# A change to a kernel

A Trainium2 kernel in raw Bass. Each change is traced through the code before it is run; then its result is given, and at the end why.

## The inputs

From the reference program:

~~~python
D_MODEL = 1024
BATCH = 1
SEQ = 256
DEPTH = 2
N_MIXERS = 2
N_HEADS = 16
HEAD_DIM = D_MODEL // N_HEADS
BLOCK_Q = 128
POOL_WINDOWS = (2, 4, 8, 16)
N_POOL_GROUPS = len(POOL_WINDOWS)
POOL_GROUP = D_MODEL // N_POOL_GROUPS
D_FF = 2816
PLE_DIM = 256
EPS = 1e-6
CHUNK = 64
Q_BLOCK = 128
ROPE_THETA = 10000.0
LN_EPS = 1e-5
RMS_EPS = 1e-6
DN_ALPHA = (2 * DEPTH) ** 0.25
DN_BETA = (8 * DEPTH) ** -0.25
N_MLA = (DEPTH + 1) // 2
N_DSA = DEPTH // 2
MLA_HEADS = 8
MLA_NOPE = 128
MLA_ROPE = 64
MLA_V = 128
MLA_Q_RANK = 384
MLA_KV_RANK = 256
MLA_IN = MLA_Q_RANK + MLA_KV_RANK + MLA_ROPE
DSA_HEADS = 8
DSA_HEAD_DIM = D_MODEL // DSA_HEADS
IDX_HEADS = 8
IDX_DIM = 64
DSA_TOPK_MAX = 256
DSA_HD = DSA_HEADS * DSA_HEAD_DIM
DSA_IN = 3 * DSA_HD + IDX_HEADS * IDX_DIM + IDX_DIM + IDX_HEADS
PEER_HEADS = 8
PEER_NKEYS = 128
PEER_EXPERTS = PEER_NKEYS * PEER_NKEYS
PEER_QDIM = 256
PEER_TOPK = 16
PEER_TOK_BLOCK = 128
_drawn_inputs = setup_inputs
def setup_inputs(seed=0):
    out = dict(first_inputs(seed))
    for name, value in second_inputs(seed + 1).items():
        if name != "x":
            out[name + "_2"] = value
    return out
def setup_inputs(seed=0):
    import zlib
    import numpy as np
    out = dict(_drawn_inputs(seed))
    spreads = {}
    factors = {'q_norm': 3.008,
     'k_norm': 3.19,
     'norm_ple': 3.528,
     'mla_q_norm_2': 8.0,
     'mla_kv_norm_2': 8.0}
    for name, (base, spread) in spreads.items():
        noise = np.random.default_rng([zlib.crc32(name.encode()), seed]).standard_normal(out[name].shape)
        drawn = base * np.exp(spread * noise) if base else spread * noise
        out[name] = __import__('jax').numpy.asarray(drawn.astype(out[name].dtype))
    for name, factor in factors.items():
        out[name] = (out[name] * factor).astype(out[name].dtype)
    return out
~~~

## The kernel

This version passes the check below. Parts that the changes do not touch are left out, as marked.

~~~python
import numpy as np
from contextlib import ExitStack, contextmanager
import concourse.bass as bass
from concourse import mybir
F32 = mybir.dt.float32
F32R = mybir.dt.float32r
U32 = mybir.dt.uint32
ALU = mybir.AluOpType
ACT = mybir.ActivationFunctionType
AX_X = mybir.AxisListType.X
P = 128
D = 1024
T = 256
TB = T // P
HALVES = 2
PARTS = TB * HALVES
KD = D // P
# ... lines 18 to 28 left out
NK = 128
K16 = 16
UNIT = 1024
RAW, SPLIT = 6, 4
# ... lines 33 to 39 left out
IDENT, IOTA, HALF, ONE, QG, KG, G_MLA = 0, 128, 256, 257, 258, 259, 260
G_NORM = 265
# ... lines 42 to 49 left out
A_XN, A_SQ = 28672, 30720
# ... lines 51 to 79 left out
    at = 0
    for part, count in unit_plan():
# ... lines 82 to 92 left out
    for at in FFN_AT:
# ... lines 94 to 99 left out
PER_FFN = sum(RELAY_PLAN)
# ... lines 101 to 114 left out
    at = 0
# ... lines 116 to 133 left out
class Tally:
    def __init__(self, eng, start=()):
        self.eng, self.at, self.step, self.i = eng, dict(start), {}, None
    def value(self, sem):
        v = self.at.get(sem.name, 0)
        return v if self.i is None else v + self.step.get(sem.name, 0) * self.i
    def after(self, sem, n=1):
        self.at[sem.name] = self.at.get(sem.name, 0) + n
        return self.value(sem)
    skip = after
    @contextmanager
    def loop(self, turns, steps):
        base = dict(self.at)
        self.step = {s.name: n for s, n in steps}
        with self.eng.Fori(0, turns) as i:
            self.i = i
            yield i
        for name in set(self.at) | set(self.step):
            grew = self.at.get(name, 0) - base.get(name, 0)
            assert grew == self.step.get(name, 0), (name, grew, self.step.get(name, 0))
            self.at[name] = base.get(name, 0) + grew * turns
        self.i, self.step = None, {}
def program(nc, stream, x_in_dram, consts, stickc, poolc, scalec, ropec, lnc, subkeys, out):
    with ExitStack() as ctx:
# ... lines 158 to 168 left out
        act_hi, act_lo = act_both[:, 0], act_both[:, 1]
# ... lines 170 to 175 left out
        def sem(name):
            return ctx.enter_context(nc.semaphore(name))
# ... lines 178 to 180 left out
        small = sb("small", [P, 96])
# ... lines 182 to 186 left out
        ps = ctx.enter_context(nc.psum_tensor("ps", [P, 8, 512], F32))
# ... lines 188 to 191 left out
        x_in = [sem(f"x_in{b}") for b in range(TB)]
        consts_in, stick_in, pool_in, rope_in, ln_in, subkeys_in = (
# ... lines 194 to 199 stand in the diff
        stat_ready = sem("stat_ready")
        mean_ready = sem("mean_ready")
        part_done = sem("part_done")
        var_ready = sem("var_ready")
        rstd_ready = sem("rstd_ready")
        scale_ready = sem("scale_ready")
        rows_ready = sem("rows_ready")
# ... lines 207 to 212 left out
        sum_ready = sem("sum_ready")
        silu_done = sem("silu_done")
        h_ready = sem("h_ready")
# ... lines 216 to 265 left out
        ident = cst[:, IDENT:IDENT + P]
        iota = cst[:, IOTA:IOTA + P]
        def area(at, n):
            return arena[:, at:at + n]
        def tok(at, n):
            return area(at, TB * n).rearrange("p (b n) -> p b n", b=TB)
        def blk(at, n, w=T):
            return area(at, n * w).rearrange("p (k t) -> p k t", k=n)
        def acc(s, n=D):
            return ps[:, 4 * s:4 * s + 4, :].rearrange("p (b h) c -> p b (h c)", b=TB)[:, :, 0:n]
        sq = tok(A_SQ, D)
        xT = blk(A_XN, KD)
# ... lines 278 to 283 stand in the diff
        keep = arena[:, :].rearrange("p (c t) -> p c t", t=T)
        stay, logw = blk(A_STAY, HEADS, PAIR), blk(A_LOGW, HEADS, PAIR)
# ... lines 286 to 289 left out
        neg_tri, neg_ones = area(A_TERMS, P), area(A_TERMS + P, P)
        neg_mask = area(A_TERMS + 2 * P, P)
# ... lines 292 to 299 left out
        QUERY_SLOTS = RAW + SPLIT + 2
# ... lines 301 to 311 left out
        gate_cells = nc.dram_tensor("gate_cells", [NK * NK * T, 1], F32)
        token = sb("token", [P, TB])
        cell, experts = hot[:, 0, :].bitcast(U32), hot[:, 1, :]
        both_rows = nc.dram_tensor("both_rows", [NK * NK, 2 * D], F32)
# ... lines 316 to 318 left out
        def half(h):
            return slice(D // HALVES * h, D // HALVES * h + D // HALVES)
# ... lines 321 to 327 left out
        def _(sp):
            for b in range(TB):
                sp.dma_start(x[:, b, :], x_in_dram[P * b:P * b + P, :]).then_inc(x_in[b], 16)
# ... lines 331 to 359 left out
            sp.wait_ge(x_ready, PARTS * 4 * DEPTH + TB * 2 * DEPTH)
# ... lines 361 to 363 left out
        def _(pool):
            t = Tally(pool)
            pool.wait_ge(consts_in, 16)
            def power(src, dst, n, ready=rstd_ready):
                pool.wait_ge(var_ready, t.after(var_ready))
                pool.tensor_tensor(small[:, dst:dst + n], small[:, src:src + n],
                                   cst[:, HALF:HALF + 1].broadcast_to([P, n]), ALU.pow).then_inc(ready, 1)
            def norm(ready=rstd_ready):
                for b in range(TB):
                    power(b, 16 + b, 1, ready)
            def x_changed(n=PARTS):
                pool.wait_ge(x_ready, t.after(x_ready, n))
            def relay(f):
                first = f * PER_FFN
                def load(n):
                    s = (first + n) % RELAY_IN
                    if n >= RELAY_IN:
                        pool.wait_ge(relay_turned, first + n - RELAY_IN + 1)
                    pool.dma_start(area(A_RELAY_IN + UNIT * s, UNIT),
                                   stream[DOWN_1 + first + n]).then_inc(relay_in[s], 16)
                for n in range(RELAY_IN):
                    load(n)
                for n in range(PER_FFN):
                    s = (first + n) % RELAY_OUT
                    pool.wait_ge(relay_turned, first + n + 1)
                    for a in range(4):
                        rows = both_rows[P * (first + n):P * (first + n) + P, T * a:T * a + T]
# ... lines 391 to 413 left out
            def load_gates(copies):
                rows = gate_cells.rearrange("(c i t) o -> c i (t o)", c=NK, i=NK)
                for b in range(TB):
                    pool.wait_ge(scattered[b], 16 * PICKS // TB)
                for c in range(NK):
                    if c >= GATE_RING:
                        pool.wait_ge(weighted, c - GATE_RING + 1)
                    pool.dma_start(hot[:, c % GATE_RING, :], rows[c]).then_inc(gates_in[c % GATE_RING], 16)
# ... lines 422 to 442 left out
            for i in range(DEPTH):
# ... lines 444 to 448 left out
                if i == 0:
                    pool.dma_start(area(A_STICKC, STICK_COLS), stickc).then_inc(stick_in, 16)
                else:
                    pool.dma_start(area(A_POOLC, 2048), poolc).then_inc(pool_in, 16)
                    pool.dma_start(area(A_SCALE, D), scalec).then_inc(pool_in, 16)
# ... lines 454 to 464 left out
            for i in range(DEPTH):
                at = M_ROPE if i == 0 else S_ROPE
                pool.dma_start(area(at, ROPE_COLS), ropec).then_inc(rope_in, 16)
# ... lines 468 to 475 left out
                pool.dma_start(area(E_SK, 2048), subkeys[i]).then_inc(subkeys_in, 16)
# ... lines 477 to 486 left out
                norm()
                x_changed(TB)
        @block.scalar
        def _(act):
            t = Tally(act, {unit_used.name: -SPLIT})
# ... lines 492 to 495 left out
            def split(n=1):
                for _ in range(n):
                    u = units[0]
                    units[0] += 1
                    act.wait_ge(landed[u % RAW], t.after(landed[u % RAW], 16))
                    free = t.after(unit_used)
                    if u >= SPLIT:
                        act.wait_ge(unit_used, free)
# ... lines 504 to 527 stand in the diff
                for b in range(4):
                    act.wait_ge(turned, t.after(turned))
                    for k in (2 * b, 2 * b + 1):
# ... lines 531 to 534 left out
                    act.activation(act_hi[:, 2 * b:2 * b + 2, :], xT[:, 2 * b:2 * b + 2, :],
                                   ACT.Copy).then_inc(turned_hi, 1)
# ... lines 537 to 544 left out
            def keep_turned(dst, banks, gain=1.0):
                for n, b in enumerate(banks):
                    act.wait_ge(turned, t.after(turned))
                    act.activation(dst[:, 512 * n:512 * n + 512], ps[:, b, :], ACT.Copy,
                                   scale=gain).then_inc(turned_kept, 1)
            def product_done():
                act.wait_ge(unit_used, t.value(unit_used))
            def keep_acc(dst, s, n=D, func=ACT.Copy, roots=0):
# ... lines 553 to 555 left out
                for b in range(TB):
                    scale = small[:, 16 + b:17 + b] if roots else 1.0
                    ins = act.activation(dst[:, b, :], acc(s, n)[:, b, :], func, scale=scale)
                ins.then_inc(acc_kept, 1)
# ... lines 560 to 591 stand in the diff
                def weights_of(p):
                    act.wait_ge(c_done, p + 1)
                    act.activation(logw[:, 2 * p:2 * p + 2, :], logit(p), ACT.Exp).then_inc(w_exp, 1)
                def output_high(p):
                    act.wait_ge(o_done, t.after(o_done))
                    act.activation(act_hi[:, p, :].rearrange("p (b q) -> p b q", b=TB), mixed(p),
                                   ACT.Copy).then_inc(o_hi, 1)
# ... lines 599 to 615 left out
            def heads_high(k, bank):
                act.wait_ge(o_done, t.after(o_done))
                act.activation(act_hi[:, k, :], ps[:, bank, 0:T], ACT.Copy).then_inc(o_hi, 1)
            def attention(sm_at, pt_at):
                sm, pT = blk(sm_at, H2, PAIR), blk(pt_at, H2, PAIR)
                for n in range(H2 + 2):
                    if n < H2:
                        act.wait_ge(max_ready, t.after(max_ready))
                        for b, (lo, hi) in enumerate(((0, P), (P, PAIR))):
                            ins = act.activation(sm[:, n, lo:hi], sm[:, n, lo:hi], ACT.Exp,
                                                 bias=stats[:, 2 * n + b:2 * n + b + 1],
                                                 accum_out=stats[:, 16 + 2 * n + b:17 + 2 * n + b])
                        ins.then_inc(e_done, 1)
                    if 1 <= n <= H2:
                        act.wait_ge(p_turned, t.after(p_turned))
                        act.activation(pT[:, n - 1, :], ps[:, 4 + (n - 1) % 2, 0:PAIR], ACT.Copy).then_inc(p_kept, 1)
                    if n >= 2:
                        heads_high(n - 2, 6 + n % 2)
            def layer_norm():
                for b in range(TB):
                    act.wait_ge(mean_ready, t.after(mean_ready))
                    act.activation(sq[:, b, :], x[:, b, :], ACT.Square,
                                   bias=small[:, 12 + b:13 + b],
                                   accum_out=small[:, 4 + b:5 + b]).then_inc(stat_ready, 1)
            def exp_gates(n, at):
                act.wait_ge(best_ready, t.after(best_ready))
                e = gates[:, at:at + K16]
                act.activation(e, e, ACT.Exp, bias=stats[:, n:n + 1],
                               accum_out=stats[:, 16 + n:17 + n]).then_inc(gates_exp, 1)
            def keep_query(u, used):
                act.wait_ge(unit_used, used + u + 1)
                act.activation(area(E_Q + T * u, T), ps[:, 4 + u % 2, 0:T], ACT.Copy).then_inc(query_kept, 1)
            def keep_scores(h):
                act.wait_ge(scores_done, t.after(scores_done))
                act.activation(area(E_S + 512 * h, 512), ps[:, 6 + h % 2, :], ACT.Copy).then_inc(score_kept, 1)
            def gathered():
# ... lines 652 to 684 left out
                for g in range(PAIRED_GROUPS, len(GROUPS)):
                    gelu(g)
                    if g == PAIRED_GROUPS:
# ... lines 688 to 694 stand in the diff
                    split(KD)
                    relayed(2 * i)
# ... lines 697 to 699 left out
                    keep_turned(area(A_QT, 2048), range(4), cst[:, QG:QG + 1])
                    split(KEY_TURN + 1)
                    keep_turned(area(A_KT, 2048), range(4), cst[:, KG:KG + 1])
# ... lines 703 to 707 left out
                else:
                    split(KD)
# ... lines 710 to 716 stand in the diff
                split(KD)
                relayed(2 * i + 1)
                product_done()
                act.wait_ge(scale_ready, TB * (2 * i + 2))
                for b in range(TB):
                    act.activation(sigma[:, b, :], acc(0)[:, b, :], ACT.Sigmoid,
                                   scale=small[:, 16 + b:17 + b]).then_inc(sigma_ready, 1)
            t.skip(x_ready, PARTS)
            for i in range(DEPTH):
                if i == 0:
                    turned_high()
# ... lines 728 to 730 left out
                if i == 0:
# ... lines 732 to 734 left out
                    for b in range(TB):
                        ins = act.activation(c_tok[:, b, :], acc(0, 704)[:, b, :], ACT.Copy)
                    ins.then_inc(acc_kept, 1)
                    act.wait_ge(acc_kept, KEPT_MLA)
                    for c, (lo, hi) in enumerate(((0, Q_RANK), (Q_RANK, Q_RANK + KV_RANK))):
                        for b in range(TB):
                            ins = act.activation(sq[:, b, lo:hi], c_tok[:, b, lo:hi], ACT.Square,
                                                 accum_out=small[:, 8 + 2 * c + b:9 + 2 * c + b])
                    ins.then_inc(stat_ready, 1)
# ... lines 744 to 770 left out
                else:
# ... lines 772 to 784 left out
                    act.activation(area(S_KIT, T), ps[:, 2, 0:T], ACT.Copy).then_inc(turned_kept, 1)
# ... lines 786 to 833 left out
                def chunk_high(c):
                    act.wait_ge(weighted, c + 1)
                    act.activation(act_hi[:, c % RING, :], keep[:, c, :], ACT.Copy).then_inc(eh_hi, 1)
# ... lines 837 to 845 left out
        def _(dve):
# ... lines 847 to 852 left out
            def split(n=1):
                for _ in range(n):
                    u = units[0]
                    units[0] += 1
                    dve.wait_ge(hi_done, t.after(hi_done))
                    dve.tensor_tensor(w_lo[:, u % RAW, :], raw[:, u % RAW, :],
                                      w_hi[:, u % SPLIT, :].bitcast(F32), ALU.subtract).then_inc(lo_done, 1)
            def product_done(pending=0):
                dve.wait_ge(unit_used, t.at[hi_done.name] + pending - SPLIT)
            def inverse_root(b, squares, eps):
# ... lines 863 to 879 stand in the diff
                                                act_hi[:, k, :].bitcast(F32), ALU.mult, ALU.subtract)
            def turned_ln():
                for b in range(4):
                    dve.wait_ge(turned_hi, t.after(turned_hi))
                    dve.tensor_tensor(act_lo[:, 2 * b:2 * b + 2, :], xT[:, 2 * b:2 * b + 2, :],
                                      act_hi[:, 2 * b:2 * b + 2, :].bitcast(F32), ALU.subtract).then_inc(act_ready, 1)
            def variance(b):
                dve.wait_ge(stat_ready, t.after(stat_ready, HALVES))
                at = 8 + HALVES * b
# ... lines 889 to 918 stand in the diff
                def relay(n):
                    dve.wait_ge(relay_in[n % RELAY_IN], 16 * (n // RELAY_IN + 1))
                    if n >= RELAY_OUT:
                        dve.wait_ge(relay_out[n % RELAY_OUT], 64 * (n // RELAY_OUT))
                    dve.transpose(area(A_RELAY_OUT + UNIT * (n % RELAY_OUT), UNIT)
                                  .rearrange("p (c k s) -> p c k s", c=4, k=KD),
                                  area(A_RELAY_IN + UNIT * (n % RELAY_IN), UNIT)
                                  .rearrange("p (k c r) -> p c k r", k=KD, c=4)).then_inc(relay_turned, 1)
                def relays(c):
# ... lines 928 to 938 stand in the diff
                    dve.tensor_tensor(prod[:, s, :], silu[:, s, :], gate_up_sum[:, s, T:2 * T],
                                      ALU.mult).then_inc(h_ready, 1)
                    if not last:
                        split()
                    dve.wait_ge(h_hi_ready, t.after(h_hi_ready))
# ... lines 944 to 958 stand in the diff
                flat = rows.rearrange("p b n -> p (b n)")
                sqf = sq.rearrange("p b n -> p (b n)")
                step(dve.tensor_tensor(sqf, flat, flat, ALU.mult))
                split()
                step(dve.tensor_reduce(small[:, 32:64], sqf.rearrange("p (h d) -> p h d", d=HD), AX_X, ALU.add))
                dve.tensor_scalar(small[:, 32:64], small[:, 32:64], scale, eps, ALU.mult,
                                  ALU.add).then_inc(var_ready, 1)
                split(4)
                dve.wait_ge(rstd_ready, t.after(rstd_ready))
                heads = flat.rearrange("p (h d) -> p h d", d=HD)
                dve.tensor_tensor(heads, heads, small[:, 64:96].unsqueeze(2).broadcast_to([P, 32, HD]),
                                  ALU.mult).then_inc(rows_ready, 1)
                split(KD - 5)
            def heads_low(k, bank):
                dve.wait_ge(o_hi, t.after(o_hi))
                dve.tensor_tensor(act_lo[:, k, :], ps[:, bank, 0:T], act_hi[:, k, :].bitcast(F32),
                                  ALU.subtract).then_inc(act_ready, 1)
            def stick_terms():
# ... lines 977 to 980 left out
                dve.tensor_scalar(neg_ones, area(A_STICKC + PAIR + P, P), -1.0, None, ALU.mult).then_inc(terms_ready, 1)
# ... lines 982 to 1055 left out
            def residual(b, h, c):
                step(dve.scalar_tensor_tensor(x[:, b, c], x[:, b, c], ALPHA, acc(0)[:, b, c], ALU.mult, ALU.add,
                                              accum_out=small[:, 8 + HALVES * b + h:9 + HALVES * b + h]))
            def mean(b):
                at = 8 + HALVES * b
                step(dve.tensor_tensor(small[:, at:at + 1], small[:, at:at + 1], small[:, at + 1:at + 2], ALU.add))
                dve.tensor_scalar(small[:, 12 + b:13 + b], small[:, at:at + 1], -1.0 / D, None,
                                  ALU.mult).then_inc(mean_ready, 1)
            def layer_norm(rows=False, pending=1):
# ... lines 1065 to 1071 stand in the diff
                dve.wait_ge(mean_ready, t.after(mean_ready, TB))
                for b in range(TB):
                    dve.wait_ge(stat_ready, t.after(stat_ready))
                    inverse_root(b, small[:, 4 + b:5 + b], LN_EPS)
                    for h in range(HALVES):
                        dve.tensor_scalar(x[:, b, half(h)], x[:, b, half(h)], small[:, 12 + b:13 + b],
                                          small[:, 16 + b:17 + b], ALU.add, ALU.mult).then_inc(rows_ready, 1)
            def finish_block(b, loaded, value):
                dve.wait_ge(loaded, value)
                xb = x[:, b, :]
                step(dve.tensor_tensor(xb, xb, ln_g, ALU.mult))
                dve.tensor_tensor(xb, xb, ln_b, ALU.add).then_inc(x_ready, 1)
            def finish_x():
                t.after(ln_in, 16)
                for b in range(TB):
                    finish_block(b, ln_in, t.value(ln_in))
# ... lines 1088 to 1094 stand in the diff
                    split(KD)
                    stick_terms()
                    head_norm(q_tok, 1.0, HD * EPS)
                    head_norm(k_tok, 1.0 / HD, EPS)
                    t.skip(acc_kept)
                    stick_breaking()
                    split(KD - 1)
                    for n in range(PARTS):
                        b, c = part(n, 1)
                        dve.tensor_tensor(x[:, b, c], acc(0)[:, b, c], x[:, b, c], ALU.add).then_inc(x_ready, 1)
                else:
                    split(KD)
                    t.skip(acc_kept)
                    turned_low()
                    dve.wait_ge(pool_in, t.after(pool_in, 32))
                    for n in range(PARTS):
# ... lines 1111 to 1122 stand in the diff
                    dve.tensor_tensor(x[:, b, c], sq[:, b, c], x[:, b, c], ALU.add).then_inc(x_ready, 1)
            for i in range(DEPTH):
                if i == 0:
                    turned_low()
# ... lines 1127 to 1131 left out
                if i == 0:
# ... lines 1133 to 1142 left out
                    dve.wait_ge(stat_ready, t.after(stat_ready))
# ... lines 1144 to 1146 left out
                    dve.wait_ge(rstd_ready, t.after(rstd_ready))
# ... lines 1148 to 1151 left out
                    ins.then_inc(rows_ready, 1)
# ... lines 1153 to 1159 left out
                    rope(heads_of(M_ROT, H2, ROPE), heads_of(M_QR, H2, ROPE), heads_of(M_RA, H2, ROPE),
                         heads_of(M_RB, H2, ROPE), tables, 32).then_inc(rows_ready, 1)
# ... lines 1162 to 1166 left out
                else:
# ... lines 1168 to 1179 left out
                    dve.tensor_copy(kid[:, :, IDX:P], kid[:, :, 0:IDX]).then_inc(rows_ready, 1)
                    split(KD)
                    dve.wait_ge(acc_kept, t.after(acc_kept))
                    rope(heads_of(S_QROT, H2, P), heads_of(A_Q, H2, P), heads_of(S_RA, H2, P),
                         heads_of(S_RB, H2, P), wide, 64).then_inc(rows_ready, 1)
# ... lines 1185 to 1206 left out
                    rope(heads_of(S_KROT, H2, P), heads_of(A_K, H2, P), heads_of(S_RA, H2, P),
                         heads_of(S_RB, H2, P), wide, 64).then_inc(rows_ready, 1)
# ... lines 1209 to 1287 left out
                def decode(n):
# ... lines 1289 to 1291 left out
                    for f in range(2):
                        half = eq[:, K16 * f:K16 * f + K16, :]
# ... lines 1294 to 1310 left out
                def merge(n, half):
                    mine, h, b = picks_of(n), n // TB, n % TB
                    first = slice(column(b), column(b) + K16 * h)
# ... lines 1314 to 1340 left out
                def rows_gathered():
# ... lines 1342 to 1346 left out
                    def dot(p, b):
                        dve.wait_ge(row_in[p % ROW_RING], 16 * (p // ROW_RING + 1))
                        dve.scalar_tensor_tensor(
                            row[:, p % ROW_RING, 0:D], row[:, p % ROW_RING, 0:D], 1.0, x_rows[:, b, :], ALU.mult, ALU.mult,
                            accum_out=dots[:, p:p + 1]).then_inc(dot_done, 1)
# ... lines 1352 to 1354 left out
                    dve.wait_ge(x_ready, PARTS * 4 * DEPTH + TB * 3)
# ... lines 1356 to 1384 left out
                step(dve.scalar_tensor_tensor(pad[:, X_P1:X_P1 + P], ident, 1.0, iota, ALU.mult, ALU.mult,
                                              accum_out=token[:, 0:1]))
# ... lines 1387 to 1416 left out
        def _(pe):
# ... lines 1418 to 1431 left out
            def rows(set_, n_units, n=D, fresh=True, at=0, then={}, by_part=False, late=()):
# ... lines 1433 to 1447 left out
            def turn(blocks, bank):
                for n, src in enumerate(blocks):
                    for b in range(TB):
                        ins = pe.transpose(ps[:, bank, T * n + P * b:T * n + P * b + P], src[:, b, :], ident)
                ins.then_inc(turned, 1)
# ... lines 1453 to 1472 stand in the diff
                              start=True, stop=False, skip_group_check=True)
            def ffn():
                def features(bank, fresh=False):
                    s = unit()
                    for k in range(KD):
# ... lines 1478 to 1482 left out
                        ins = pe.matmul(ps[:, bank, T:2 * T], low, act_hi[:, k, :], start=False, stop=k == KD - 1,
                                        skip_group_check=True)
                    return ins
                def gate_up(s, fresh=False):
                    features(4 + 2 * s, fresh).then_inc(unit_used, 1)
                    features(5 + 2 * s).then_inc(unit_used, 1)
                def down(s, last=False):
                    pe.wait_ge(h_lo_ready, t.after(h_lo_ready))
                    slot = unit()
                    for b in range(TB):
                        lhs = h_hi[:, s, P * b:P * b + P], h_lo[:, s, P * b:P * b + P]
                        for h in range(HALVES):
                            ins = mm3(ps[:, 2 * b + h, :], lhs, w(slot, 512 * h, 512), False, last,
                                      skip_group_check=True)
                            if last and (b, h) != (TB - 1, HALVES - 1):
# ... lines 1498 to 1505 stand in the diff
                        gate_up(j % 2)
                        down(j % 2)
                t.skip(sum_ready, 2)
# ... lines 1509 to 1554 left out
            def attention(sm_at, pt_at, terms):
# ... lines 1556 to 1567 left out
                for n in range(1, H2 + 2):
                    if n <= H2:
# ... lines 1570 to 1573 left out
                        for c in range(3):
                            ins = pe.transpose(ps[:, 4 + h % 2, P * c:P * c + P],
                                               sm[:, h, P * c:P * c + P], ident)
# ... lines 1577 to 1588 left out
                        scores(n + 3)
                t.skip(s_used, 4)
# ... lines 1591 to 1597 stand in the diff
                    def turn_keys():
                        pe.wait_ge(rows_ready, t.after(rows_ready))
                        pe.wait_ge(turned_kept, t.after(turned_kept, 4))
                        turn_rows(k_tok, range(4))
                    rows(0, KD)
                    rows(1, KD, fresh=False)
                    pe.wait_ge(acc_kept, t.after(acc_kept))
                    pe.wait_ge(rows_ready, t.after(rows_ready))
                    turn_rows(q_tok, range(4))
                    pe.wait_ge(acc_kept, t.after(acc_kept))
                    rows(1, KD, fresh=False, then={KEY_TURN: turn_keys})
                    stick_breaking()
                    rows(0, KD, fresh=False, by_part=True, late=(KD - 2, KD - 1))
                else:
                    rows(0, KD)
                    pe.wait_ge(acc_kept, t.after(acc_kept))
                    pe.wait_ge(pool_in, t.after(pool_in, 32))
                    mats = area(A_POOLC, 2048).rearrange("p (g b t) -> p g b t", g=4, b=TB)
# ... lines 1616 to 1625 left out
                    for b in range(TB):
                        for g in range(4):
                            dst = ps[:, 2 * b + g // 2, T * (g % 2):T * (g % 2) + T]
                            mm3(dst, a(2 * g, P * b, P), w(s0, T * g, T), True, False)
                            ins = mm3(dst, a(2 * g + 1, P * b, P), w(s1, T * g, T), False, True)
# ... lines 1631 to 1637 stand in the diff
                sp_, s0, s1 = unit(), unit(), unit()
                for b in range(TB):
                    for h in range(HALVES):
                        for n, s in enumerate((s0, s1)):
                            ins = mm3(ps[:, 4 + 2 * b + h, :], w(sp_, T * n + P * b, P), w(s, 512 * h, 512),
                                      n == 0, n == 1)
                        if (b, h) != (TB - 1, HALVES - 1):
                            ins.then_inc(part_done, 1)
                ins.then_inc(unit_used, 3)
            t.skip(x_ready, PARTS * (4 * DEPTH - 1))
            for i in range(DEPTH):
                if i == 0:
                    pe.wait_ge(x_ready, t.after(x_ready, PARTS))
                    turn_by_halves(x)
                else:
                    norm(x)
                if i == 0:
                    c_tok, krd = tok(M_C, 704), tok(M_KRD, P)
                    rows(0, KD, 704)
                    pe.wait_ge(rows_ready, t.after(rows_ready))
# ... lines 1658 to 1686 left out
                    pe.wait_ge(rows_ready, t.after(rows_ready))
# ... lines 1688 to 1695 left out
                else:
                    qiT, kiT = blk(S_IT, 4), area(S_KIT, T)
                    def turn_indexer():
                        pe.wait_ge(acc_kept, t.after(acc_kept))
                        pe.wait_ge(rows_ready, t.after(rows_ready))
# ... lines 1701 to 1721 left out
                    pe.wait_ge(rows_ready, t.after(rows_ready))
                    turn_rows(tok(S_QROT, D), range(4))
                    pe.wait_ge(acc_kept, t.after(acc_kept))
                    pe.wait_ge(rows_ready, t.after(rows_ready))
# ... lines 1726 to 1832 left out
def _columns(w, chunk=P):
# ... lines 1834 to 1911 left out
def _shape_tables():
# ... lines 1913 to 1926 left out
    for at, dim in ((0, ROPE), (512, P)):
        inv = np.float32(10000.0) ** (-np.arange(0, dim, 2, dtype=np.float32) / np.float32(dim))
        ang = np.arange(T, dtype=np.float32)[:, None] * inv[None, :].astype(np.float32)
        half = dim // 2
# ... lines 1931 to 1933 left out
    chunk = np.arange(T) // 64
# ... lines 1935 to 1963 left out
~~~

## The check

Each version is built for the chip and then run in the instruction-level simulator with its race detector on. The run must end, and the outputs must be finite and agree with the reference within bounds. A version can fail by a data race, a semaphore race, a deadlock, NaN or inf, wrong values, a read of memory that it has not written, or a refusal by the build. The simulator fills memory that was never written with NaN and refuses most reads of bytes that still belong to an earlier tile. The race detector takes semaphore waits and drains, with what follows from them, as order. Queue order serves between TensorE's matmuls and transposes, except in the row-tile case below; on another engine it does not order a compute instruction's write after an earlier compute instruction's read, whatever the distance. It also counts as data races, when nothing orders them, two engines on one PSUM bank and 32-partition quadrant, reads included; two matmuls from different row tiles of one tiling mode into one bank and quadrant; and two Pool instructions in which different Q7 cores both read or both write the same 16 partitions, the cores being counted from each operand's start partition. A wait on an engine's compute instruction covers its earlier compute instructions. Most reads of SBUF or PSUM bytes last written under another tensor's name are refused, padding included.

## Change 1, to the kernel above

~~~diff
--- before.py
+++ after.py
@@ -194,6 +194,10 @@
             sem(n) for n in ("consts_in", "stick_in", "pool_in", "rope_in", "ln_in", "subkeys_in"))
         first_ln_in = sem("first_ln_in")
         act_step = sem("act_step")
+        gate_ready = sem("gate_ready")
+        roots_spread = sem("roots_spread")
+        roots_kept = sem("roots_kept")
+        half_roots = sem("half_roots")
         sigma_ready = sem("sigma_ready")
         dve_step = sem("dve_step")
         x_ready = sem("x_ready")
@@ -278,6 +282,7 @@
         q_tok, k_tok, v_tok = tok(A_Q, D), tok(A_K, D), tok(A_V, D)
         qT, kT = blk(A_QT, KD), blk(A_KT, KD)
         silu, prod = blk(A_FFN, 2), blk(A_FFN + 2 * T, 2)
+        spread = area(A_XN, T)
         gate_up_sum, gate_up_low = blk(A_FFN + 8 * T, 2, 2 * T), blk(A_FFN + 12 * T, 2, 2 * T)
         def two(a):
             return a.rearrange("p (n t) -> p n t", n=2)
@@ -504,24 +509,26 @@
                     act.activation(w_hi[:, u % SPLIT, :], raw[:, u % RAW, :], ACT.Copy).then_inc(hi_done, 1)
             def unit_steps(n):
                 return [(landed[s], 16 * n // RAW) for s in range(RAW)] + [(unit_used, n)]
-            def squares(first=False):
+            def square(b, h, first=False):
+                if first:
+                    act.wait_ge(x_in[b], 16)
+                else:
+                    act.wait_ge(x_ready, t.after(x_ready))
+                n = 8 + HALVES * b + h
+                act.activation(sq[:, b, half(h)], x[:, b, half(h)], ACT.Square,
+                               accum_out=small[:, n:n + 1]).then_inc(stat_ready, 1)
+            def squares():
                 for b in range(TB):
                     for h in range(HALVES):
-                        if first:
-                            act.wait_ge(x_in[b], 16)
-                        else:
-                            act.wait_ge(x_ready, t.after(x_ready))
-                        n = 8 + HALVES * b + h
-                        act.activation(sq[:, b, half(h)], x[:, b, half(h)], ACT.Square,
-                                       accum_out=small[:, n:n + 1]).then_inc(stat_ready, 1)
-            def turned_high(gain=None, banks=4):
-                for b in range(banks):
+                        square(b, h)
+            def turned_high(gain=None, banks=range(4), at=4):
+                for b in banks:
                     act.wait_ge(turned, t.after(turned))
                     if gain is None:
-                        ins = act.activation(act_hi[:, 2 * b:2 * b + 2, :], ps[:, 4 + b, :], ACT.Copy)
+                        ins = act.activation(act_hi[:, 2 * b:2 * b + 2, :], ps[:, at + b, :], ACT.Copy)
                     else:
                         for k in (2 * b, 2 * b + 1):
-                            ins = act.activation(act_hi[:, k, :], ps[:, 4 + b, (k % 2) * T:(k % 2) * T + T],
+                            ins = act.activation(act_hi[:, k, :], ps[:, at + b, (k % 2) * T:(k % 2) * T + T],
                                                  ACT.Copy, scale=cst[:, gain + k:gain + k + 1])
                     ins.then_inc(turned_hi, 1)
             def turned_ln(n):
@@ -560,32 +567,40 @@
             def relayed(f):
                 for s in range(RELAY_OUT):
                     act.wait_ge(relay_out[s], 64 * len(range(s, (f + 1) * PER_FFN, RELAY_OUT)))
-            def norm(g, pending, first=False):
-                squares(first)
-                split()
+            def early_norm(g, pending, first=False, at=4):
+                gain = G_NORM + KD * g
+                square(0, 0, first)
+                square(0, 1, first)
                 if first:
+                    split()
                     act.wait_ge(consts_in, 16)
-                turned_high(G_NORM + KD * g)
-                split(pending - 1)
+                turned_high(gain, range(2), at)
+                square(1, 0, first)
+                turned_high(gain, range(2, 4), at)
+                square(1, 1, first)
+                split(pending - first)
             def late_norm(g):
                 turned_high(G_NORM + KD * g)
                 split()
                 squares()
             def ffn():
-                def chunk(s, units_after=1, splits=3):
+                def chunk(s, units_after=1, splits=3, spread_roots=False):
                     act.wait_ge(unit_used, t.value(unit_used) + units_after)
                     act.activation(two(gate_up_low[:, s, :]), ps[:, 4 + 2 * s:6 + 2 * s, T:2 * T],
                                    ACT.Copy).then_inc(low_kept, 1)
                     split()
-                    act.wait_ge(sum_ready, t.after(sum_ready))
+                    if spread_roots:
+                        act.wait_ge(roots_spread, t.after(roots_spread))
+                        act.activation(spread, ps[:, 0, 0:T], ACT.Copy).then_inc(roots_kept, 1)
+                    act.wait_ge(gate_ready, t.after(gate_ready))
                     act.activation(silu[:, s, :], gate_up_sum[:, s, 0:T], ACT.Silu).then_inc(silu_done, 1)
                     split()
                     act.wait_ge(h_ready, t.after(h_ready))
                     act.activation(h_hi[:, s, :], prod[:, s, :], ACT.Copy).then_inc(h_hi_ready, 1)
                     split(splits - 2)
-                chunk(0, 2, 2)
+                chunk(0, 2, 2, True)
                 chunk(1, 2)
-                with t.loop(5, [(h_ready, 4), (sum_ready, 4)] + unit_steps(12)):
+                with t.loop(5, [(h_ready, 4), (gate_ready, 4)] + unit_steps(12)):
                     for j in range(4):
                         chunk(j % 2)
             def stick_breaking():
@@ -688,7 +703,7 @@
                         diagonals(g - 1)
                     diagonals(g)
             for i in range(DEPTH):
-                norm(4 * i, SPLIT if i == 0 else 3, i == 0)
+                early_norm(4 * i, SPLIT if i == 0 else 3, i == 0, 0 if i else 4)
                 ffn()
                 late_norm(4 * i + 1)
                 if i == 0:
@@ -710,7 +725,7 @@
                     relayed(2 * i)
                     keep_acc(q_tok, 0, roots=3)
                     turned_high()
-                norm(4 * i + 2, 1 + i)
+                early_norm(4 * i + 2, 1 + i)
                 ffn()
                 late_norm(4 * i + 3)
                 act.preload_act_table_set("sigmoid_and_others")
@@ -863,17 +878,17 @@
                 dve.tensor_scalar(small[:, b:b + 1], squares, 1.0 / D, eps, ALU.mult,
                                   ALU.add).then_inc(var_ready, 1)
                 dve.wait_ge(rstd_ready, t.after(rstd_ready))
-            def turned_low(gain=None):
+            def turned_low(gain=None, at=4):
                 for b in range(4):
                     dve.wait_ge(turned_hi, t.after(turned_hi))
                     if gain is None:
                         ins = dve.tensor_tensor(act_lo[:, 2 * b:2 * b + 2, :].rearrange("p k t -> p (k t)"),
-                                                ps[:, 4 + b, :],
+                                                ps[:, at + b, :],
                                                 act_hi[:, 2 * b:2 * b + 2, :].rearrange("p k t -> p (k t)").bitcast(F32),
                                                 ALU.subtract)
                     else:
                         for k in (2 * b, 2 * b + 1):
-                            ins = low_with_gain(k, ps[:, 4 + b, (k % 2) * T:(k % 2) * T + T], gain)
+                            ins = low_with_gain(k, ps[:, at + b, (k % 2) * T:(k % 2) * T + T], gain)
                     ins.then_inc(act_ready, 1)
             def low_with_gain(k, src, gain):
                 return dve.scalar_tensor_tensor(act_lo[:, k, :], src, cst[:, gain + k:gain + k + 1],
@@ -889,30 +904,24 @@
                 step(dve.tensor_tensor(small[:, at:at + 1], small[:, at:at + 1], small[:, at + 1:at + 2], ALU.add))
                 dve.tensor_scalar(small[:, b:b + 1], small[:, at:at + 1], 1.0 / D, EPS, ALU.mult,
                                   ALU.add).then_inc(var_ready, 1)
-            def norm(g, pending, first=False):
-                for b in range(TB):
-                    if b or first:
-                        variance(b)
-                    dve.wait_ge(rstd_ready, t.after(rstd_ready))
-                    for h in range(HALVES):
-                        dve.tensor_scalar(sq[:, b, half(h)], x[:, b, half(h)], small[:, 16 + b:17 + b], None,
-                                          ALU.mult).then_inc(rows_ready, 1)
+            def early_norm(g, pending, first=False, at=4):
                 if first:
                     dve.wait_ge(consts_in, 16)
                     split()
-                turned_low(G_NORM + KD * g)
-                split(pending - first)
+                turned_low(G_NORM + KD * g, at)
+                split()
+                for b in range(TB):
+                    variance(b)
+                split(pending - first - 1)
             def late_norm(g, pending):
                 turned_low(G_NORM + KD * g)
                 split(pending)
                 for b in range(TB):
                     variance(b)
-            def part(n, pending, root=True):
+            def part(n, pending):
                 if n < PARTS - 1:
                     dve.wait_ge(part_done, t.after(part_done))
                 else:
-                    if root:
-                        variance(0)
                     product_done(pending)
                 return n // HALVES, half(n % HALVES)
             def ffn():
@@ -928,11 +937,15 @@
                     for _ in range(RELAY_PLAN[c]):
                         relay(relayed[0])
                         relayed[0] += 1
-                def chunk(s, splits=3, last=False):
+                def chunk(s, splits=3, last=False, spread_roots=False):
                     dve.wait_ge(low_kept, t.after(low_kept))
                     dve.tensor_tensor(two(gate_up_sum[:, s, :]), ps[:, 4 + 2 * s:6 + 2 * s, 0:T],
                                       two(gate_up_low[:, s, :]), ALU.add).then_inc(sum_ready, 1)
                     dve.wait_ge(sum_ready, t.after(sum_ready))
+                    if spread_roots:
+                        dve.wait_ge(roots_kept, t.after(roots_kept))
+                    dve.tensor_tensor(gate_up_sum[:, s, 0:T], gate_up_sum[:, s, 0:T], spread,
+                                      ALU.mult).then_inc(gate_ready, 1)
                     if not last:
                         split()
                     dve.wait_ge(silu_done, t.after(silu_done))
@@ -944,15 +957,18 @@
                     dve.tensor_tensor(h_lo[:, s, :], prod[:, s, :], h_hi[:, s, :].bitcast(F32),
                                       ALU.subtract).then_inc(h_lo_ready, 1)
                     split(splits if last else splits - 2)
-                chunk(0, 2)
+                chunk(0, 2, spread_roots=True)
+                dve.wait_ge(rstd_ready, t.after(rstd_ready, TB))
+                dve.tensor_scalar(small[:, 20:22], small[:, 16:18], 0.5, None, ALU.mult).then_inc(half_roots, 1)
+                dve.wait_ge(half_roots, t.after(half_roots))
                 relays(0)
                 for c in range(1, FC - 1):
                     chunk(c % 2)
                     relays(c)
                 chunk(1, 2, True)
                 for n in range(PARTS):
-                    b, c = part(n, 2, False)
-                    dve.scalar_tensor_tensor(x[:, b, c], acc(0)[:, b, c], 0.5, x[:, b, c], ALU.mult,
+                    b, c = part(n, 2)
+                    dve.scalar_tensor_tensor(x[:, b, c], acc(0)[:, b, c], small[:, 20 + b:21 + b], x[:, b, c], ALU.mult,
                                              ALU.add).then_inc(x_ready, 1)
             def head_norm(rows, scale, eps):
                 dve.wait_ge(acc_kept, t.after(acc_kept))
@@ -1065,7 +1081,7 @@
                 if rows:
                     dve.wait_ge(up_used, PICKS)
                 for n in range(PARTS):
-                    b, c = (n // HALVES, half(n % HALVES)) if rows else part(n, pending, False)
+                    b, c = (n // HALVES, half(n % HALVES)) if rows else part(n, pending)
                     residual(b, n % HALVES, c)
                     if n % HALVES == HALVES - 1:
                         mean(b)
@@ -1088,7 +1104,7 @@
             step(dve.memset(zero[:, :].bitcast(F32), 0.0))
             dve.memset(hot[:, :, :], 0.0).then_inc(blank_ready, 1)
             for i in range(DEPTH):
-                norm(4 * i, SPLIT if i == 0 else 3, i == 0)
+                early_norm(4 * i, SPLIT if i == 0 else 3, i == 0, 0 if i else 4)
                 ffn()
                 late_norm(4 * i + 1, 2)
                 if i == 0:
@@ -1111,12 +1127,12 @@
                         b, c = part(n, 2)
                         step(dve.tensor_tensor(sq[:, b, c], acc(0)[:, b, c], area(A_SCALE, D)[:, c], ALU.mult))
                         dve.tensor_tensor(x[:, b, c], sq[:, b, c], x[:, b, c], ALU.add).then_inc(x_ready, 1)
-                norm(4 * i + 2, 1 + i)
+                early_norm(4 * i + 2, 1 + i)
                 ffn()
                 late_norm(4 * i + 3, 2)
                 split(KD)
                 for n in range(PARTS):
-                    b, c = part(n, 3, i == 0)
+                    b, c = part(n, 3)
                     if n % HALVES == 0:
                         dve.wait_ge(sigma_ready, t.after(sigma_ready))
                     step(dve.tensor_tensor(sq[:, b, c], acc(1)[:, b, c], sigma[:, b, c], ALU.mult))
@@ -1453,20 +1469,22 @@
             def turn_rows(src, banks):
                 for n, bank in enumerate(banks):
                     turn([src[:, :, P * k:P * k + P] for k in (2 * n, 2 * n + 1)], bank)
-            def turn_by_halves(src, ready=None, before=0):
+            def turn_by_halves(src, ready=None, before=0, loaded=None, at=4):
                 for b in range(TB):
+                    if loaded is not None:
+                        pe.wait_ge(loaded[b], 16)
                     for k in range(KD):
                         if ready is not None and k % (KD // HALVES) == 0:
                             pe.wait_ge(ready, before + HALVES * b + k // (KD // HALVES) + 1)
-                        ins = pe.transpose(ps[:, 4 + k // 2, T * (k % 2) + P * b:T * (k % 2) + P * b + P],
+                        ins = pe.transpose(ps[:, at + k // 2, T * (k % 2) + P * b:T * (k % 2) + P * b + P],
                                            src[:, b, P * k:P * k + P], ident)
                         if b == TB - 1 and k % 2:
                             ins.then_inc(turned, 1)
             def norm(src=sq):
                 turn_by_halves(src, rows_ready, t.value(rows_ready))
                 t.skip(rows_ready, PARTS)
-            def late_norm(changes):
-                turn_by_halves(x, x_ready, PARTS * (changes - 1))
+            def late_norm(changes, at=4):
+                turn_by_halves(x, x_ready, PARTS * (changes - 1), at=at)
             def open_acc():
                 for b in range(4):
                     pe.matmul(ps[:, b, :], zero[0:1, :], zero[0:1, :].unsqueeze(1).broadcast_to([1, 4, P]),
@@ -1498,8 +1516,14 @@
                                 ins.then_inc(part_done, 1)
                     ins.then_inc(unit_used, 1)
                 gate_up(0, True)
+                pe.wait_ge(rstd_ready, t.after(rstd_ready, TB))
+                for b in range(TB):
+                    root = small[:, 16 + b:17 + b].broadcast_to([P, P])
+                    ins = pe.matmul(ps[:, 0, P * b:P * b + P], root, ident, start=True, stop=True)
+                ins.then_inc(roots_spread, 1)
+                gate_up(1)
+                pe.wait_ge(roots_kept, t.after(roots_kept))
                 open_acc()
-                gate_up(1)
                 with t.loop(5, [(lo_done, 12), (h_lo_ready, 4), (sum_ready, 4)]):
                     for j in range(4):
                         pe.wait_ge(sum_ready, t.after(sum_ready))
@@ -1591,7 +1615,10 @@
                 pe.wait_ge(act_ready, t.after(act_ready, 2))
             pe.wait_ge(consts_in, 16)
             for i in range(DEPTH):
-                norm()
+                if i == 0:
+                    turn_by_halves(x, loaded=x_in)
+                else:
+                    late_norm(4 * i, 0)
                 ffn()
                 late_norm(4 * i + 1)
                 if i == 0:
@@ -1631,7 +1658,9 @@
                             if g % 2 and (b, g) != (TB - 1, 3):
                                 ins.then_inc(part_done, 1)
                     ins.then_inc(unit_used, 2)
-                norm()
+                late_norm(4 * i + 2)
+                if i == 0:
+                    t.skip(rstd_ready, 2)
                 ffn()
                 late_norm(4 * i + 3)
                 rows(0, KD)
~~~

### Trace

1. Hunks in order.
- New semaphores `gate_ready`, `roots_spread`, `roots_kept`, `half_roots`.
- New view `spread = area(A_XN, T)`, arena columns 28672 to 28928, the start of `xT`.
- ACT: `squares` is split into `square(b, h)`; `turned_high` gains a bank list and `at`; `norm` becomes `early_norm`; the FFN chunk copies `ps[:, 0, 0:T]` to `spread` and waits on `gate_ready` before Silu.
- ACT main loop: `at` is 0 for the first norm of layer 1, else 4.
- DVE: `turned_low` gains `at`; the x-times-root rows are gone; `part` loses `root`; each chunk multiplies the gate half by `spread`; `small[:, 20:22]` holds half roots, used in the x update.
- PE: x is transposed directly, into banks `at`..`at+3`; two matmuls spread the roots into bank 0; `open_acc` moves after `gate_up(1)`; `rstd_ready` is waited and skipped.

2. Arithmetic. The transposed x carries the gain but no root. The gate is multiplied by the root before Silu. The up half lacks its root, and the final update uses `small[:, 20 + b:21 + b]` = 0.5·root per token. The root depends on the token alone, so it passes through the down product. The values agree with the old norm.

3. Root matmul: stationary `small[:, 16+b]` broadcast to [P, P], moving `ident`. Element (m, n) is the sum over k of root[k]·ident[k, n] = root[n], for every m. Columns P·b of bank 0 then hold token n's root on all partitions, which is the layout that `gate_up_sum[:, s, 0:T]` needs. The operands are in SBUF and the output is 128 columns of one bank. `start=True` for b=1 clears bits only, so b=0's data stays.

4. `spread`: ACT writes it after `roots_spread`, and DVE waits `roots_kept` before the first multiply. Chunks 1 to 21 come later on DVE. The next FFN's write by ACT follows waits on later DVE work (`h_ready`, `x_ready`). The left-out users of A_XN in between cannot be traced; the printed `xT` users are layer-norm code, and none stands inside an FFN.

5. Bank 0 inside the FFN. Roots matmul, ACT copy, `roots_kept`, then `open_acc` after `pe.wait_ge(roots_kept, ...)`. That is ordered. Before the matmul, with `at=0`, bank 0 was read by ACT `turned_high` and DVE `turned_low`; `gate_up(0, True)` consumes all of `act_lo`, although its `act_ready` waits stand in left-out lines.

6. Could the new waits deadlock? PE stops at `rstd_ready` after `gate_up(0)`, which needs two units. DVE's second split waits on `hi_done` 2. ACT reaches that after its four squares, which need `x_in` or `x_ready` only, and its turned reads, which need PE transposes only. Then `variance` gets four `stat_ready`, Pool computes the roots, and PE goes on. ACT splits: 1+3 on the first, 3 for layer 1, and 1 or 2 after the mixers. DVE splits: 1+1+2, 1+2, and 1 or 2. The counts match.

7. Root counts on PE: the FFN takes 2, the skip of 2 in layer 0 stands for the two `head_norm` calls, then 2, then 2 and 2 in layer 1. DVE counts 2, 1+1, 2, 2, 2. They agree. ACT's loop lists `gate_ready` 4 and PE keeps `sum_ready`, each matching four chunks.

8. Reuse of `small[:, 16:18]`: Pool overwrites it for the late norm after a later `var_ready`. DVE has waited `half_roots` by then, and PE's read is covered by `roots_spread`, `roots_kept` and DVE's wait. Closed.

9. The transposes no longer wait for `rows_ready`, only for `x_ready` part by part. Which banks do they enter, and who last read them? With `at=4` after a mixer, banks 4 to 7 last served the mixer, and DVE's update follows the whole output product, which consumed those results.

10. With `at=0`, layer 1 runs `late_norm(4, 0)`: `before` = 4·3 = 12. For b=0, k=0..3 it waits `x_ready` 13 and writes banks 0 and 1; k=4..7 waits 14 and writes banks 2 and 3 (`at + k // 2`), columns 0 to 127 and 256 to 383. The previous user of banks 0 to 3 is `acc(0)` of the gate product of the preceding block: ACT runs `act.activation(sigma[:, b, :], acc(0)[:, b, :], ACT.Sigmoid, ...)`. `acc(0)` b=0 is banks 0 and 1; b=1 is banks 2 and 3.

11. Does `x_ready` 14 imply that the Sigmoid of b=1 is over? DVE waits for sigma only under `if n % HALVES == 0`: n=0 takes count 1 and n=2 takes count 2. Parts 0 and 1, which give `x_ready` 13 and 14, follow the first Sigmoid only. `part(0)` and `part(1)` wait on `part_done`, which PE itself raises from banks 4 and 5. So banks 0 and 1 are covered, and banks 2 and 3 are not.

12. Another path? After `rows(0, KD)` PE takes `sp_, s0, s1`, whose splits ACT issues in `split(KD)`, before the Sigmoids: four units ahead plus eight makes twelve, against eleven needed. So `lo_done` says nothing of sigma. PE's `norm()` wait on `rows_ready` is removed; under the old code DVE's b=0 rows also came before sigma-covered parts only by DVE's program order, after all four parts. In the new code ACT's squares come after the Sigmoids, but PE waits on none of them before the transposes. No wait orders PE's write of banks 2 and 3 after ACT's read of `acc(0)[:, 1, :]`.

13. In time the second Sigmoid likely ends early, since ACT starts it when the gate product is done and PE still has its other product to run. Between two engines the detector takes only waits and drains, with what follows from them, as order, so likely timing does not close the gap. The PSUM page of the Trainium skill has the rule: two engines on one bank and quadrant must be kept apart by semaphores, whatever the columns.

14. Weighing: the arithmetic, counts, splits and root matmul hold. The fault found is the layer 1 transposes of b=0, k=4..7 into banks 2 and 3, unordered after ACT's Sigmoid read of block 1. Nothing earlier was found to fail. The forecast is a data race reported on PSUM; the doubt left is an ordering in left-out lines.

Verdict before the run: it fails with a data race (chance of passing: 24 in 100).

### Result

The version failed with a data race.

~~~text
PsumBankConflict: PSUM bank conflict (core 0): PE WRITE(ps) and the earlier Activation READ(ps) both use PSUM bank 2, partitions 0-31, and nothing orders them: the earlier instruction is Activation instruction #406 and engine PE is only synchronized with Activation instructions through #405.
Prior Instruction I-4624 : ACT Activation out=[dt.float32@arena_set+1024:[[32768, 128], [1, 1024]]] in=[dt.float32@ps_set+1024:[[4096, 128], [1, 1024]], 0, dt.float32@small_set+17:[[96, 128], [1, 1]], 0] func=ActivationFunctionType.Sigmoid  update:S[sigma_ready]++1
Current Instruction I-16103 :  PE Matmult wait:S[x_ready]>=14 out=[dt.float32@ps_set+1024:[[4096, 128], [1, 128]]] in=[dt.float32@cst_set:[[393, 128], [1, 128]], dt.float32@x_set+512:[[2048, 128], [1, 128]]] start_tensor_calc=True stop_tensor_calc=True is_transpose=True tile_size=(128, 128) tile_position=(0, 0) 
~~~

## Trying a fix

Steps 10 to 12 found it: Activation #406 is block 1's Sigmoid, reading banks 2 and 3, while PE with `x_ready` 14 knows only #405, block 0's. `late_norm(4 * i, 0)` needs a wait for both `sigma_ready` increments of the preceding layer; only this call enters banks 0 to 3.

~~~diff
--- before.py
+++ after.py
@@ -1619,4 +1619,5 @@
                     turn_by_halves(x, loaded=x_in)
                 else:
+                    pe.wait_ge(sigma_ready, TB * i)
                     late_norm(4 * i, 0)
                 ffn()
~~~

Layer 0 raises `sigma_ready` twice, so in layer 1 `TB * i` is 2 and PE is ordered after both Sigmoids. They need only the finished gate product and Pool's `scale_ready`, and PE has issued its whole second product by then, so no deadlock is expected. Layer 1's own increments come long after this wait. The count is absolute and leaves the tallies alone. What remains is a fault hidden behind this one, in left-out lines. Chance of passing: 87 in 100.

The patched version passed the check.

The pass confirms that PE's order after both Sigmoids closes the reported gap; it was not run on a chip. The patch cures the fault. It orders a little more than the fault needs: `k` = 0 to 3 enter banks 0 and 1, covered at `x_ready` 13; a wait before `k` = 4 would do. "Only this call enters banks 0 to 3" is false: `turn_rows(q_tok, range(4))` does too. "They need only" omits ACT's earlier `relayed(2 * i + 1)`.

## Why change 1 failed

The deciding rule is the PSUM page's in the Trainium skill: two engines on one bank and quadrant need a semaphore between them. In the passing kernel `norm()` waited on `rows_ready`, which DVE raised after all four parts, and so after both sigma waits; it also used banks 4 to 7. An overlap on a chip would raise `PSUM_COLLISION`. By the pages' timings, the second Sigmoid (about 1.1 µs) likely ends during DVE's four 512-column operations (about 2.8 µs).

The trace in hindsight. The forecast before the first run was right. Steps 10 and 11 decided it: wait 14, banks 2 and 3, only the first Sigmoid covered.

Step 9 is false in "DVE's update follows the whole output product". Parts 0 to 2 wait only `part_done`; only the last calls `product_done`. Its "only for `x_ready`" also leaves out layer 0's first norm, whose transposes wait `x_in`.

Step 12 is false in "DVE's b=0 rows also came before sigma-covered parts". Those rows came after all four parts. Its unit count, 4 + 8 = 12 against 8 + 3 = 11, holds.

Steps 4 and 5 rested partly on left-out lines: other users of `A_XN`, and the `act_ready` waits. The failing run settles the doubt in step 14 about an unseen ordering: there is none. The patched version keeps the root matmul and the splits unchanged, so steps 3 and 6 stand in the simulator.

To carry over. When a change lets PE start on partial results and into other PSUM banks, check for each first write that the waits before it, at their exact values, imply the end of every other engine's earlier reads and writes of that bank and quadrant, part by part.
